# A change to a kernel

A Trainium2 kernel in raw Bass. Each change is traced through the code before it is run; then its result is given, and at the end why.

## The inputs

From the reference program:

~~~python
D_MODEL = 1024
BATCH = 1
SEQ = 1024
DEPTH = 2
GRID_W = 64
N_HEADS = 16
HEAD_DIM = D_MODEL // N_HEADS
NA_ROWS = 8
NA_COLS = 16
NA_QCOLS = NA_COLS
NA_KCOLS = 2 * NA_COLS
GQA_KV_HEADS = 4
GQA_GROUP = N_HEADS // GQA_KV_HEADS
Q_BLOCK = 128
ROPE_THETA = 10000.0
ROPE_PAIRS = HEAD_DIM // 4
N_GROUPS = 4
EXPERTS_PER_GROUP = 8
N_EXPERTS = N_GROUPS * EXPERTS_PER_GROUP
TOP_K = 2
D_EXPERT = D_MODEL // 2
MOE_BLOCK = 128
N_MIXERS = 2
N_NA_LAYERS = (DEPTH + 1) // 2
N_GQA_LAYERS = DEPTH // 2
DEEPNORM_ALPHA = (2 * DEPTH) ** 0.25
DEEPNORM_BETA = (8 * DEPTH) ** -0.25
ADA_INIT = 0.2
LN_EPS = 1e-5
RMS_EPS = 1e-6
DEPTH_2 = 1
CHUNK = 64
MLA_WIDTH = D_MODEL // 2
MLA_V_DIM = 64
MLA_HEADS = MLA_WIDTH // MLA_V_DIM
MLA_QK_NOPE = 64
MLA_QK_ROPE = 32
MLA_Q_RANK = D_MODEL // 4
MLA_KV_RANK = D_MODEL // 8
GDN_WIDTH = D_MODEL // 4
GDN_HEAD_DIM = 64
GDN_HEADS = GDN_WIDTH // GDN_HEAD_DIM
GDN_CONV = 4
POOL_WIDTH = D_MODEL - MLA_WIDTH - GDN_WIDTH
POOL_GROUPS = 4
def setup_inputs(seed=0):
    out = dict(first_inputs(seed))
    for name, value in second_inputs(seed + 1).items():
        if name != "x":
            out[name + "_2"] = value
    return out
def setup_inputs(seed=0):
    import zlib
    import numpy as np
    out = dict(_drawn_inputs(seed))
    spreads = {}
    factors = {'ada_b': 3.514,
     'na_rpb': 5.571,
     'gqa_q_norm': 8.0,
     'gqa_k_norm': 8.0,
     'moe_b_group': 5.332,
     'moe_b_expert': 4.68,
     'mla_q_norm_2': 8.0,
     'mla_kv_norm_2': 7.638,
     'gdn_a_log_2': 3.067,
     'gdn_out_norm_2': 19.689,
     'pool_scale_2': 10.57,
     'router_b_group_2': 28.07,
     'router_b_expert_2': 6.434}
    for name, (base, spread) in spreads.items():
        noise = np.random.default_rng([zlib.crc32(name.encode()), seed]).standard_normal(out[name].shape)
        drawn = base * np.exp(spread * noise) if base else spread * noise
        out[name] = __import__('jax').numpy.asarray(drawn.astype(out[name].dtype))
    for name, factor in factors.items():
        out[name] = (out[name] * factor).astype(out[name].dtype)
    return out
~~~

## The kernel

This version passes the check below. Parts that the changes do not touch are left out, as marked.

~~~python
import math
from contextlib import ExitStack
import numpy as np
import concourse.bass as bass
from concourse import mybir
P = 128
F32 = mybir.dt.float32
I32 = mybir.dt.int32
U32 = mybir.dt.uint32
ALU = mybir.AluOpType
ACT = mybir.ActivationFunctionType
AX = mybir.AxisListType
ds = bass.ds
S = 1024
D = 1024
TILES = S // P
GRID_W = 64
HEAD = 64
# ... lines 19 to 26 left out
FULL_BIAS = 15 * GRID_W
INNER_BIAS = 9 * GRID_W
class Stage:
# ... lines 30 to 36 left out
    def sb(self, name, shape, dt=F32):
        return self.stack.enter_context(self.nc.sbuf_tensor(f"{self.name}_{name}", shape, dt))
    def ps(self, name, shape, dt=F32):
        return self.stack.enter_context(self.nc.psum_tensor(f"{self.name}_{name}", shape, dt))
    def sem(self, name):
        self.sems.append(self.nc.alloc_semaphore(f"{self.name}_{name}"))
        return self.sems[-1]
    def credit(self, pool, sems, source):
        spare = self.sb("spare", [1, 16])
        for sem in sems:
# ... lines 47 to 51 left out
        if error[0] is None:
            self.nc.clear_and_free_semaphores(self.sems)
            self.nc.all_engine_barrier()
        return self.stack.__exit__(*error)
def held(eng, marks, sem, value):
    eng.wait_ge(sem, value)
    eng.sem_inc(marks, 1)
def keep_clock(pe, bank, ident, count):
    wide = ident[:, :].unsqueeze(1).to_broadcast([P, 4, P])
    for _ in range(count):
        pe.matmul(bank[:, :].rearrange("p (m n) -> p m n", n=P), ident[:, :], wide, start=True, stop=True)
class Room:
    def __init__(self, flat):
        self.flat, self.used = flat, 0
    def take(self, shape):
        size = math.prod(shape[1:])
        view = self.flat[0:shape[0], self.used:self.used + size]
        self.used += size
        if len(shape) == 2:
            return view
        names = "abc"[:len(shape) - 1]
        return view.rearrange(f"p ({' '.join(names)}) -> p {' '.join(names)}", **dict(zip(names, shape[1:])))
def rows(ap):
# ... lines 75 to 102 stand in the diff
                for dst, row in ahead:
                    sp.dma_start(dst, row).then_inc(ahead_in, 16)
# ... lines 105 to 116 stand in the diff
                        for h in range(2):
# ... lines 118 to 186 stand in the diff
                def exponentials(n):
                    for h in range(2):
# ... lines 189 to 208 stand in the diff
    STEPS, ITEMS = KC * (QUARTERS - 1), 48
    H, R, C = a["na_rpb"].shape[1:]
    wv = w.rearrange("(c p) n -> p c n", p=P)
    xT = a["x_turned"].rearrange("(c p) s -> p c s", p=P)
    flat_table = table.rearrange("c h r k -> (c h r k)").rearrange("(p n) -> p n", p=P)
    with Stage(nc, name) as st:
        first_cols, ones = st.sb("first_cols", [P, 4 * KC + 1]), st.sb("ones", [P, 32])
        ccol = first_cols[:, 0:2 * KC].rearrange("p (n c) -> p n c", n=2)
        bcol, sel = first_cols[:, 2 * KC:4 * KC], first_cols[:, 4 * KC:]
        cact, col = st.sb("cact", [P, 2, KC]), st.sb("col", [P, 2 * KC])
        brow = st.sb("brow", [P, 2, CW])
        part, row = st.sb("part", [P, 2, 2 * P]), st.sb("row", [P, 2, CW])
        hT = st.sb("hT", [P, KC, S])
        wt = st.sb("wt", [P, 2, KC, CW])
        total = Room(keep["flat"]).take([P, 2, QW])
        zero = st.sb("zero", [P, flat_table.shape[1]])
        acc = [st.ps(f"acc{e}", [P, 512]) for e in range(BANKS)]
        mps, ms = [st.ps(f"mp{e}", [P, 512]) for e in range(2)], [st.ps(f"ms{e}", [P, 512]) for e in range(2)]
        mp = mps[0]
        c_in, act_done, ones_set, lifted = (st.sem(n) for n in ("c_in", "act_done", "ones_set", "lifted"))
        m_in, x_in, w0_in = ([st.sem(f"{n}{k}") for k in range(KC)] for n in ("m_in", "x_in", "w0_in"))
        x1_in = st.sem("x1_in")
        w_in = [st.sem(f"w_in{j}") for j in range(2)]
# ... lines 232 to 236 left out
        zeroed, cleared, spread = st.sem("zeroed"), st.sem("cleared"), st.sem("spread")
# ... lines 238 to 242 left out
        def first_buffer(k):
            return (qT, kT)[k // 4][:, 2 * (k % 4):2 * (k % 4) + 2].rearrange("p a n -> p (a n)").rearrange("p (c n) -> p c n", c=KC)
        def place_of(n):
            return n % 4, n % 8 // 4
        with st.block() as block:
            @block.sync
            def _(sp):
                def load_step(s):
# ... lines 251 to 255 left out
                    if k == 3:
                        if q >= 3:
                            sp.wait_ge(row_added, q - 2)
                        sp.dma_start(brow[:, q % 2], bias.rearrange("(g n) -> g n", g=4).unsqueeze(1).to_broadcast([4, 32, CW])).then_inc(brow_in[q % 2], 16)
# ... lines 260 to 277 left out
                for tile, src in keep["loads"]:
                    sp.dma_start(tile, src).then_inc(kept_in, 16)
                sp.wait_ge(kept_in, 16 * len(keep["loads"]))
            @block.gpsimd
            def _(pool):
# ... lines 283 to 292 left out
                for c in range(8):
                    pool.dma_start(table[c, :, 8:8 + R, :], a["na_rpb"][0][:, :, 7 - c:31 - c]).then_inc(spread, 16)
                pool.wait_ge(spread, 16 * 8)
                for r in range(16):
                    pool.dma_start(spread_table[8 * r:8 * r + 8, :, :], table[:, :, 15 - r:31 - r, :].rearrange("c h r k -> c h (r k)")).then_inc(spread, 16)
                for q in range(7, QUARTERS):
                    store_row(q)
                pool.wait_ge(spread, 16 * 24)
# ... lines 301 to 303 left out
            def _(pe):
# ... lines 305 to 327 left out
                def add_up(q):
# ... lines 329 to 331 left out
                    for g in range(4):
                        last = pe.matmul(mp[32 * g:32 * g + 32, :], ones[:, :], total[:, q % 2, g * CW:(g + 1) * CW], start=True, stop=True)
                    last.then_inc(row_done, 1)
                def item(n):
# ... lines 336 to 338 left out
                    pe.wait_ge(mm_cp[n % 2], (n - BANKS) // 2 + 1)
                    for k in range(KC):
                        if c < 4:
                            i, half = place_of(n)
                            if c == 0 and i == 0:
                                pe.wait_ge(h_ready, KC + k + 1)
                            last = pe.matmul(acc[n % BANKS][:, :], wt[:, c % 2, k, i * P:(i + 1) * P], hT[:, k, half * 512:(half + 1) * 512],
                                             start=k == 0, stop=k == KC - 1)
                        else:
                            t = n % 8
                            last = pe.matmul(acc[n % BANKS][:, :], hT[:, k, t * P:(t + 1) * P], wt[:, c % 2, k], start=k == 0, stop=k == KC - 1)
                    last.then_inc(mm_done, 1)
                pe.wait_ge(ones_set, 1)
                for _ in range(3):
                    pe.matmul(acc[0][0:32, :].rearrange("p (m n) -> p m n", n=32), ones[:, :], ones[:, :].unsqueeze(1).to_broadcast([P, 16, 32]),
# ... lines 354 to 359 left out
                for k in range(KC):
# ... lines 361 to 363 left out
                    by_channels(k, range(2, BANKS))
# ... lines 365 to 367 left out
                for n in range(BANKS, ITEMS):
# ... lines 369 to 371 left out
            def evacuate_item(eng, n, copy, scaled):
                c = n // 8
                eng.wait_ge(mm_done, n + 1)
                if c < 4:
                    i, half = place_of(n)
                    dst = (qT if c < 2 else kT)[:, c % 2 * 4 + i, half * 512:(half + 1) * 512]
                else:
                    if n < 34:
                        eng.wait_ge(weighed, STEPS)
                    dst = v[:, n % 8, c % 2 * 512:(c % 2 + 1) * 512]
                (scaled if c < 2 else copy)(dst, acc[n % BANKS][:, :]).then_inc(mm_cp[n % 2], 1)
            @block.scalar
            def _(act):
                copy = lambda o, i: act.activation(o, i, ACT.Copy)
                act.wait_ge(c_in, 16)
                act.activation(cact[:, :, :], ccol, ACT.Silu).then_inc(act_done, 1)
                for k in range(KC):
                    act.wait_ge(part_done, k + 1)
                    if k >= 2:
                        act.wait_ge(sum_done, k - 1)
                    copy(part[:, k % 2], mps[k % 2][:, 0:2 * P]).then_inc(part_cp, 1)
                for n in range(ITEMS):
                    if n % 2:
                        evacuate_item(act, n, copy, lambda o, i: act.activation(o, i, ACT.Copy, scale=-HEAD ** -0.5))
            @block.vector
            def _(dve):
                def weigh(s):
# ... lines 399 to 401 left out
                    if k == 0:
                        if q >= 3:
                            dve.wait_ge(row_done, q - 2)
                        dve.tensor_scalar(total[:, q % 2], mw[:, s % RING], by, None, ALU.mult).then_inc(weighed, 1)
                    else:
                        dve.wait_ge(weighed, s)
                        dve.scalar_tensor_tensor(total[:, q % 2], mw[:, s % RING], by, total[:, q % 2], ALU.mult, ALU.add).then_inc(weighed, 1)
                def move(k, half):
                    part_of = hT[:, k, half * 512:(half + 1) * 512]
# ... lines 411 to 442 left out
def neighbour_pairs(nc, name, a, spread_table, qT, kT, v, flat, ident, raw, w_out, ahead):
    H, PAIRS = 16, 8
    UNITS = PAIRS * TILES
    HALO = 3 * P
    with Stage(nc, name) as st:
# ... lines 448 to 450 left out
        biased, probs = st.sb("biased", [P, 2, 2, HALO]), spare.take([P, 4, HALO]).rearrange("p (s h) n -> p s h n", s=2)
        probsT = spare.take([P, 12, P]).rearrange("p (s h i) q -> p s h i q", s=2, h=2)
        low, total, inv = st.sb("low", [P, 2, 2]), st.sb("total", [P, 2, 2]), st.sb("inv", [P, 2, 2, HEAD])
        inv_rows = st.sb("inv_rows", [P, 2, P])
        scores = [st.ps(f"scores{s}", [P, 2, 512]) for s in range(2)]
        turn = [st.ps(f"turn{e}", [P, 512]) for e in range(2)]
# ... lines 457 to 459 left out
        s_ready, b_done, p_ready = st.sem("s_ready"), st.sem("b_done"), st.sem("p_ready")
        t_done, evac = st.sem("t_done"), [st.sem(f"evac{e}") for e in range(2)]
        r_ready, pv_done, rb_done, o_done = (st.sem(n) for n in ("r_ready", "pv_done", "rb_done", "o_done"))
# ... lines 463 to 466 left out
        with st.block() as block:
            @block.sync
            def _(sp):
                sp.dma_start(mask[:, :, :], a["na_masks"]).then_inc(m_in, 16)
                for n in range(4):
                    sp.dma_start(raw[:, 4 * n:4 * n + 4], spread_table[:, 4 * n:4 * n + 4]).then_inc(t_in[n], 16)
                sp.wait_ge(built, 2 * H)
                for dst, row in ahead:
                    sp.dma_start(dst, row).then_inc(ahead_in, 16)
                for j in range(PAIRS):
                    sp.wait_ge(s_ready, 2 * TILES * (j + 1))
                    sp.dma_start(kT[:, j], w_out[j * P:(j + 1) * P, :]).then_inc(ahead_in, 16)
                sp.wait_ge(ahead_in, 16 * (len(ahead) + PAIRS))
            @block.gpsimd
            def _(pool):
                pool.wait_ge(m_in, 16)
                by_step = lambda ap: ap.rearrange("p (d r c) -> p d r c", d=3, c=8)
                for h in range(H):
                    pool.wait_ge(t_in[h // 4], 16)
                    for i, dst in enumerate((inner, edge)):
                        pool.tensor_tensor(by_step(dst[:, h]), by_step(mask[:, i]), raw[:, h].rearrange("p (r d c) -> p d r c", d=3, c=8),
                                           ALU.subtract).then_inc(built, 1)
            @block.tensor
            def _(pe):
                def score(n):
# ... lines 492 to 495 left out
                    for h in range(2):
                        half = slice(h * HEAD, (h + 1) * HEAD)
                        last = pe.matmul(scores[s][:, h, 0:nt * P], qT[half, j, g * P:(g + 1) * P], kT[half, j, lo * P:(lo + nt) * P],
                                         start=True, stop=True)
                        last.then_inc(s_ready, 1)
                def turn_probs(n):
                    nt = keys(n)[1]
                    for h in range(2):
                        pe.wait_ge(p_ready, 2 * n + h + 1)
                        if n:
                            pe.wait_ge(evac[h], n)
                        for i in range(nt):
                            last = pe.transpose(turn[h][:, i * P:(i + 1) * P], probs[:, n % 2, h, i * P:(i + 1) * P], ident[:, :])
                        last.then_inc(t_done, 1)
                def combine(n):
                    j, s = n // TILES, n % 2
                    lo, nt, _ = keys(n)
                    if n >= 2:
                        pe.wait_ge(o_done, n - 1)
                    for e in range(2):
                        pe.wait_ge(evac[e], n + 1)
                    for i in range(nt):
                        for h in range(2):
                            pe.matmul(out[s][h * HEAD:(h + 1) * HEAD, 0:P], v[:, lo + i, j * P + h * HEAD:j * P + (h + 1) * HEAD],
                                      probsT[:, s, h, i], start=i == 0, stop=i == nt - 1)
                    pe.wait_ge(r_ready, n + 1)
                    pe.transpose(out[s][:, P:2 * P], inv[:, s].rearrange("p h w -> p (h w)"), ident[:, :]).then_inc(pv_done, 1)
# ... lines 523 to 525 left out
                for n in range(UNITS):
                    turn_probs(n)
                    if n + 2 < UNITS:
# ... lines 529 to 531 left out
                combine(UNITS - 1)
            def evacuate(eng, e, n, copy):
                nt = keys(n)[1]
                eng.wait_ge(t_done, 2 * n + e + 1)
                copy(probsT[:, n % 2, e, 0:nt].rearrange("p i q -> p (i q)"), turn[e][:, 0:nt * P]).then_inc(evac[e], 1)
            @block.vector
            def _(dve):
                def add_bias(n):
# ... lines 540 to 544 left out
                    for h in range(2):
                        dve.wait_ge(s_ready, 2 * n + h + 1)
                        dve.tensor_tensor_reduce(biased[:, s, h, 0:nt * P], scores[s][:, h, 0:nt * P], table_of[:, 2 * j + h, d0 * P:(d0 + nt) * P],
                                                 scale=1.0, scalar=3e38, op0=ALU.add, op1=ALU.min,
                                                 accum_out=low[:, s, h:h + 1]).then_inc(b_done, 1)
                def inverse(n):
                    dve.wait_ge(p_ready, 2 * n + 2)
                    dve.reciprocal(inv[:, n % 2], total[:, n % 2].unsqueeze(2).to_broadcast([P, 2, HEAD])).then_inc(r_ready, 1)
                def scaled_out(n):
                    j, g, s = n // TILES, n % TILES, n % 2
                    dve.wait_ge(rb_done, n + 1)
                    dve.tensor_tensor(qT[:, j, g * P:(g + 1) * P], out[s][:, 0:P], inv_rows[:, s], ALU.mult).then_inc(o_done, 1)
                add_bias(0)
                add_bias(1)
                for n in range(UNITS):
                    inverse(n)
                    evacuate(dve, 0, n, dve.tensor_copy)
                    if n + 2 < UNITS:
                        add_bias(n + 2)
                    if n:
                        scaled_out(n - 1)
                scaled_out(UNITS - 1)
            @block.scalar
            def _(act):
                copy = lambda o, i: act.activation(o, i, ACT.Copy)
                def exponentials(n):
                    nt, s = keys(n)[1], n % 2
                    for h in range(2):
                        act.wait_ge(b_done, 2 * n + h + 1)
                        act.activation(probs[:, s, h, 0:nt * P], biased[:, s, h, 0:nt * P], ACT.Exp, bias=low[:, s, h:h + 1], scale=-1.0,
                                       accum_out=total[:, s, h:h + 1]).then_inc(p_ready, 1)
                def spread(n):
                    s = n % 2
                    act.wait_ge(pv_done, n + 1)
                    copy(inv_rows[:, s], out[s][:, P:2 * P]).then_inc(rb_done, 1)
# ... lines 580 to 587 left out
def steps(eng, sem, base):
    count = [0]
    def step(ins):
        count[0] += 1
        ins.then_inc(sem, 1)
        eng.wait_ge(sem, base + count[0])
    return step
def last_norm(nc, name, x, given, alpha, x_out, pairs, gates, ident):
    HALF, DEEP = D // 2, 4
    with Stage(nc, name) as st:
        each = st.sb("each", [P, 2, TILES, P])
        g, b = given
        xt, first, second = (st.sb(n, [P, TILES, D]) for n in ("xt", "first", "second"))
        z, o, spare = st.sb("z", [P, DEEP, D]), st.sb("o", [P, DEEP, D]), st.sb("spare", [P, 2, D])
        warm = st.sb("warm", [P, 1])
        total, mean, square, inv, rstd = (st.sb(n, [P, TILES]) for n in ("total", "mean", "square", "inv", "rstd"))
# ... lines 604 to 607 left out
        squared, eps_added, inv_done, root_done, centred, o_done = (
            st.sem(n) for n in ("squared", "eps_added", "inv_done", "root_done", "centred", "o_done"))
        with st.block() as block:
            @block.sync
            def _(sp):
                for t in range(TILES):
                    for k, dst in enumerate((first, second)):
                        sp.dma_start(dst[:, t], pairs[k * S + t * P:k * S + (t + 1) * P, :]).then_inc(y_in[t], 16)
                    sp.dma_start(xt[:, t], x[t * P:(t + 1) * P, :]).then_inc(x_in[t], 16)
                for t in range(DEEP, TILES):
                    sp.wait_ge(o_done, t + 1)
                    sp.dma_start(x_out[t * P:(t + 1) * P, :], o[:, t % DEEP]).then_inc(o_st[t], 16)
                for t in range(TILES):
                    sp.wait_ge(o_st[t], 16)
            @block.gpsimd
            def _(pool):
                for t in range(DEEP):
                    pool.wait_ge(o_done, t + 1)
                    pool.dma_start(x_out[t * P:(t + 1) * P, :], o[:, t % DEEP]).then_inc(o_st[t], 16)
            @block.tensor
            def _(pe):
                pe.wait_ge(scaled, 1)
                for t in range(TILES):
                    if t >= DEEP:
                        pe.wait_ge(z_done, t - DEEP + 1)
                    pe.wait_ge(y_in[t], 32)
                    for n in range(2):
                        for k, src in enumerate((first, second)):
                            last = pe.matmul(y[t % DEEP][:, n * HALF:(n + 1) * HALF], each[:, k, t], src[:, t, n * HALF:(n + 1) * HALF],
                                             start=k == 0, stop=k == 1)
                    last.then_inc(y_done, 1)
            @block.scalar
            def _(act):
# ... lines 641 to 646 left out
                def spread(t):
                    act.wait_ge(mean_done, t + 1)
                    if t > 0:
                        act.wait_ge(squared, t)
                    act.activation(spare[:, 1], z[:, t % DEEP], ACT.Square, bias=mean[:, t:t + 1], accum_out=square[:, t:t + 1]).then_inc(squared, 1)
# ... lines 652 to 662 left out
            def _(dve):
# ... lines 664 to 673 left out
                def inverse(t):
                    dve.wait_ge(squared, t + 1)
                    dve.tensor_scalar(inv[:, t:t + 1], square[:, t:t + 1], 1.0 / D, LN_EPS, ALU.mult, ALU.add).then_inc(eps_added, 1)
                    dve.wait_ge(eps_added, t + 1)
                    dve.reciprocal(inv[:, t:t + 1], inv[:, t:t + 1]).then_inc(inv_done, 1)
# ... lines 679 to 697 left out
def norm_qkv(nc, name, x, given, alpha, x_out, pairs, gates, w, q_gain, k_gain, a, qT, kT, v, scale):
    KC, HALF, TURN, HQ, HK = D // P, D // 2, 2, 16, 4
    NH = HQ + HK
    W, QKW = w.shape[1], NH * HEAD
    GROUPS = W // 512
    FILLS = 5
    out_rows = x_out.rearrange("(r g c) n -> g r c n", g=TILES, c=GRID_W // TILES)
    with Stage(nc, name) as st:
        ident = a["kept_ident"]
# ... lines 707 to 711 left out
        bn, mv, inv, rstd = st.sb("bn", [P, 2, 2, 6]), st.sb("mv", [P, 2, 2]), st.sb("inv", [P, 2]), st.sb("rstd", [P, 2])
# ... lines 713 to 717 left out
        turn = [st.ps(f"turn{j}", [P, 512]) for j in range(TURN)]
# ... lines 719 to 722 left out
        turned, evac, mm_done, qkv_cp, squared = (st.sem(n) for n in ("turned", "evac", "mm_done", "qkv_cp", "squared"))
# ... lines 724 to 727 left out
        parts = ((0, HQ), (HQ, NH))
        fills = {}
# ... lines 730 to 733 left out
        with st.block() as block:
# ... lines 735 to 754 left out
            def _(pool):
                for t in range(2, TILES):
                    pool.wait_ge(x_ready, t - 1)
                    pool.wait_ge(x_st[t % 2], 16 * (t // 2))
                    for k, dst in enumerate((z, y2)):
                        pool.dma_start(dst[:, t % 2], pairs[k * S + t * P:k * S + (t + 1) * P, :]).then_inc(later_in[t % 2], 16)
            @block.tensor
            def _(pe):
                def fill(key, sources):
                    f = fills[key]
                    if f >= TURN:
                        pe.wait_ge(evac, f - TURN + 1)
                    for i, src in enumerate(sources):
                        last = pe.transpose(turn[f % TURN][:, i * P:(i + 1) * P], src, ident[:, :])
                    last.then_inc(turned, 1)
# ... lines 770 to 800 left out
            def _(act):
# ... lines 802 to 813 left out
                def spread_qk(t):
                    cols = slice(t * P, (t + 1) * P)
                    for n in range(3):
                        f = fills["qk", t, n]
                        act.wait_ge(turned, f + 1)
                        src = turn[f % TURN][:, :].rearrange("p (k s) -> p k s", k=4)
# ... lines 820 to 928 left out
def norm_mix(nc, name, x, given, alpha, x_out, pairs, gates, room, w, q_gain, kv_gain, w_uq, w_ukv, a, padded, qT, kT, v, scale):
    KC, HALF, TURN, MH, DK = D // P, D // 2, 2, 8, 96
    RQ, RKV, RR = 256, 128, 32
    LAT = RQ + RKV + RR
    W = w.shape[1]
# ... lines 934 to 936 left out
    with Stage(nc, name) as st:
        ident = a["kept_ident"]
# ... lines 939 to 944 left out
        bn, mv, inv, rstd = st.sb("bn", [P, 2, 2, 6]), st.sb("mv", [P, 2, 2]), st.sb("inv", [P, 2]), st.sb("rstd", [P, 2])
# ... lines 946 to 953 left out
        turn = [st.ps(f"turn{j}", [P, 512]) for j in range(TURN)]
# ... lines 955 to 959 left out
        turned, evac, mm_done, pr_cp, lat_cp, summed = (st.sem(n) for n in ("turned", "evac", "mm_done", "pr_cp", "lat_cp", "summed"))
        lv, lat_root, lat_ready, up_done, up_cp, qv, q_ready = (st.sem(n) for n in ("lv", "lat_root", "lat_ready", "up_done", "up_cp", "qv", "q_ready"))
        pr_st, zeroed, z_st, blank = st.sem("pr_st"), st.sem("zeroed"), st.sem("z_st"), st.sem("blank")
        half = lambda u, f: u[..., f * (RR // 2):(f + 1) * (RR // 2)]
        fills = {("h", 0, 0): 0, ("h", 0, 1): 1}
# ... lines 965 to 968 left out
        with st.block() as block:
# ... lines 970 to 998 left out
            def _(pool):
                pool.memset(zero[:, :], 0.0).then_inc(zeroed, 1)
                pool.memset(latn[:, :], 0.0).then_inc(blank, 1)
                for t in range(2, TILES):
                    pool.wait_ge(x_ready, t - 1)
                    pool.wait_ge(x_st[t % 2], 16 * (t // 2))
                    for k, dst in enumerate((z, y2)):
                        pool.dma_start(dst[:, t % 2], pairs[k * S + t * P:k * S + (t + 1) * P, :]).then_inc(later_in[t % 2], 16)
            @block.tensor
            def _(pe):
                def fill(key, sources):
                    f = fills[key]
                    if f >= TURN:
                        pe.wait_ge(evac, f - TURN + 1)
                    for i, src in enumerate(sources):
                        last = pe.transpose(turn[f % TURN][:, i * P:(i + 1) * P], src, ident[:, :])
                    last.then_inc(turned, 1)
# ... lines 1016 to 1230 left out
def latent_attention(nc, name, qT, kT, v_dram, ident, ahead, *, heads, dk, taps, shifted):
    PAIRS = heads // 2
    UNITS = PAIRS * TILES
    TURN = 3
    first, fills = [], 0
# ... lines 1236 to 1239 left out
    with Stage(nc, name) as st:
        v = st.sb("v", [P, TILES, heads * HEAD])
        probs = st.sb("probs", [P, 2, 2, S])
        probsT = st.sb("probsT", [P, 2, 2, TILES, P])
        top = st.sb("top", [P, 2, 2])
        total = st.sb("total", [P, 2, 2])
        inv = st.sb("inv", [P, 2, 2, HEAD])
        inv_rows = st.sb("inv_rows", [P, P])
        scores = [st.ps(f"scores{h}", [P, S]) for h in range(2)]
        turn = [st.ps(f"turn{b}", [P, 512]) for b in range(TURN)]
        out = st.ps("out", [P, 512])
        v_in, ahead_in = st.sem("v_in"), st.sem("ahead_in")
        s_ready, masked, max_ready, p_ready = st.sem("s_ready"), st.sem("masked"), st.sem("max_ready"), st.sem("p_ready")
        t_done = st.sem("t_done")
        evac = [st.sem(f"evac{e}") for e in range(2)]
# ... lines 1255 to 1258 left out
        r_ready, pv_done, rb_done, o_done = st.sem("r_ready"), st.sem("pv_done"), st.sem("rb_done"), st.sem("o_done")
        def evacuated(eng, fill):
            eng.wait_ge(evac[fill % 2], fill // 2 + 1)
# ... lines 1262 to 1264 left out
        with st.block() as block:
            @block.sync
            def _(sp):
                sp.dma_start(v[:, :, :], rows(v_dram)).then_inc(v_in, 16)
                for dst, src in ahead:
                    sp.dma_start(dst, src).then_inc(ahead_in, 16)
                for t in range(2, TILES):
                    sp.wait_ge(convolved, t - 1)
                    for s in range(GDN_TAPS):
                        sp.dma_start(xt[:, t % 2, s], padded[t * P + s:(t + 1) * P + s, at_taps:at_taps + 3 * GDN_W]).then_inc(taps_in[t % 2], 16)
                sp.wait_ge(ahead_in, 16 * len(ahead))
                for j in range(2):
                    sp.wait_ge(taps_in[j], 16 * GDN_TAPS * (TILES // 2 - 1))
            @block.tensor
            def _(pe):
# ... lines 1280 to 1290 left out
                def turn_probs(n, i):
                    h, g, count = turns(n)[i]
                    f = first[n] + i
                    if g == 0:
                        pe.wait_ge(p_ready, 2 * n + h + 1)
                    if f >= TURN:
                        evacuated(pe, f - TURN)
                    for m in range(count):
                        last = pe.transpose(turn[f % TURN][:, m * P:(m + 1) * P], probs[:, n % 2, h, (4 * g + m) * P:(4 * g + m + 1) * P], ident[:, :])
                    last.then_inc(t_done, 1)
# ... lines 1301 to 1324 left out
            def evacuate_probs(eng, e, n, copy):
                for i, (h, g, count) in enumerate(turns(n)):
                    f = first[n] + i
                    if f % 2 == e:
                        eng.wait_ge(t_done, f + 1)
                        copy(probsT[:, n % 2, h, 4 * g:4 * g + count].rearrange("p k q -> p (k q)"), turn[f % TURN][:, 0:count * P]).then_inc(evac[e], 1)
            @block.gpsimd
            def _(pool):
                pool.wait_ge(ahead_in, 16 * len(ahead))
                for t in range(TILES):
# ... lines 1335 to 1340 left out
                    for s in range(1, GDN_TAPS):
                        pool.wait_ge(weighted, 6 * t + 3 + s if s > 1 else 6 * t + 4)
                        done = pool.tensor_tensor(homes[t], homes[t], xt[:, j, s], ALU.add)
# ... lines 1344 to 1353 left out
                def inverse(n):
                    dve.wait_ge(p_ready, 2 * n + 2)
                    dve.reciprocal(inv[:, n % 2], total[:, n % 2].unsqueeze(2).to_broadcast([P, 2, HEAD])).then_inc(r_ready, 1)
                def scaled_out(n):
                    j, t = n // TILES, n % TILES
                    dve.wait_ge(rb_done, n + 1)
                    dve.tensor_tensor(qT[:, 2 * j, t * P:(t + 1) * P], out[:, 0:P], inv_rows[:, :], ALU.mult).then_inc(o_done, 1)
# ... lines 1361 to 1380 left out
                def spread(n):
                    act.wait_ge(pv_done, n + 1)
                    if n:
                        act.wait_ge(o_done, n)
                    copy(inv_rows[:, :], out[:, P:2 * P]).then_inc(rb_done, 1)
# ... lines 1386 to 1398 left out
    sources = row(mod, part), ln_g.partition_broadcast(P), ln_b.partition_broadcast(P), row(mod_next, part_next), row(mod_next, part_next + 1)
    return list(zip(given, sources)) + [(wr, w_router.rearrange("(c p) n -> p c n", p=P))]
def out_norm(nc, name, weight_of, wr, given, x, alpha, x_out, h_out, keep, srcT, place=lambda k: k, room=None, x_room=None):
    KC, HALF, TURN = D // P, D // 2, 3
# ... lines 1403 to 1405 left out
        ident, lg = keep["ident"], keep["raw"]
        xt = st.sb("xt", [P, TILES, D]) if x_room is None else x_room.rearrange("p (t n) -> p t n", t=TILES)
        z, xn, h = (st.sb(n, [P, 2, D]) for n in ("z", "xn", "h"))
        bn, mv, inv, rstd = st.sb("bn", [P, 2, 2, 6]), st.sb("mv", [P, 2, 2]), st.sb("inv", [P, 2]), st.sb("rstd", [P, 2])
        hT = st.sb("hT", [P, 2, KC, P]) if room is None else room[:, 0:2, :].rearrange("p j (k s) -> p j k s", k=KC)
        acc = [st.ps(f"acc{j}", [P, D]) for j in range(2)]
        turn = [st.ps(f"turn{j}", [P, 512]) for j in range(TURN)]
        lp = st.ps("lp", [P, 512])
        x_in = [st.sem(f"x_in{j}") for j in range(2)]
        turned, evac, mm_done, l_done, l_cp = (st.sem(n) for n in ("turned", "evac", "mm_done", "l_done", "l_cp"))
# ... lines 1416 to 1419 left out
        order, fills = [], {}
# ... lines 1421 to 1426 left out
            def _(sp):
                sp.dma_start(xt[:, 0:2], rows(x)[:, 0:2]).then_inc(x_in[0], 16)
                sp.dma_start(xt[:, 2:], rows(x)[:, 2:]).then_inc(x_in[1], 16)
                for t in range(TILES):
                    sp.wait_ge(h_ready, t + 1)
                    sp.dma_start(h_out[t * P:(t + 1) * P, :], h[:, t % 2]).then_inc(h_st[t % 2], 16)
                    sp.wait_ge(x_ready, t + 1)
                    sp.dma_start(x_out[t * P:(t + 1) * P, :], xn[:, t % 2]).then_inc(x_st[t % 2], 16)
                for j in range(2):
                    sp.wait_ge(x_st[j], 16 * TILES // 2)
                    sp.wait_ge(h_st[j], 16 * TILES // 2)
# ... lines 1438 to 1476 left out
                def evacuate(t):
                    for c in range(2):
                        f = fills[t, c]
                        act.wait_ge(turned, f + 1)
                        copy(hT[:, t % 2, 4 * c:4 * c + 4], turn[f % TURN][:, :].rearrange("p (k s) -> p k s", k=4)).then_inc(evac, 1)
# ... lines 1482 to 1569 left out
        first, last = {}, {}
        for n, (_, parts) in enumerate(self.blocks):
# ... lines 1572 to 1585 left out
        free, uses, before = [-1] * slots, [0] * slots, [None] * slots
# ... lines 1587 to 1597 left out
def mixture(nc, name, keep, bt, constants, h, wg, wu, wd, pairs, layer, row_table, gate_row, ahead, layout):
    F = wg.shape[-1]
    KC, FC = D // P, F // P
    UNIT = KC * F
    RING, SPILL_BLOCKS, TURNS = layout.slots, layout.spill, layout.spill // GROUP
    G, E, T, X = N_GROUPS, PER_GROUP, TILES, N_EXPERTS
    by_expert = lambda w: w.rearrange("l e (p c) f -> (l e) p (c f)", p=P)
    sources = {"g": by_expert(wg), "u": by_expert(wu), "d": by_expert(wd)}
# ... lines 1606 to 1613 left out
    DEEP = 4 if layout.joint else 3
    ident, cst, raw, tok_id = (keep[n] for n in ("ident", "cst", "raw", "tok_id"))
    with Stage(nc, name) as st:
        sb = st.sb
# ... lines 1618 to 1630 left out
        first, best = listed("first", [P, T, E]), [in_hid(f"best{k}", [P, T]) for k in range(2)]
# ... lines 1632 to 1634 left out
        both, upto, sums = listed("both", [P, T, X]), listed("upto", [P, T, X]), in_hid("sums", [P, X])
# ... lines 1636 to 1645 left out
        pl, ps, turns = sb("pl", [1, X], U32), sb("ps", [1, SPILL_BLOCKS], U32), sb("turns", [1, 1], U32)
# ... lines 1647 to 1653 left out
        turn = [st.ps(f"turn{b}", [P, 512]) for b in range(2)]
# ... lines 1655 to 1667 left out
        done = {m_: st.sem(f"{m_}_done") for m_ in ("u", "d")}
# ... lines 1669 to 1675 left out
        half = [slice(0, 4), slice(4, 8)]
# ... lines 1677 to 1699 left out
        at = {}
# ... lines 1701 to 1730 left out
                    step(dve.tensor_tensor(both[:, :, :].rearrange("p t (g e) -> p t g e", g=G), chosen, by_group(first[:, :, :]), ALU.mult), "both")
# ... lines 1732 to 2186 left out
GDN_TAPS = 4
GDN_HELD = {"early": [11776], "z": [TILES, GDN_W], "square": [6, P], "small": [8, 64], "ab": [TILES, 2 * GDN_H], "al": [GDN_H], "dtb": [GDN_H], "og": [64]}
def gdn_loads(held, padded, first, first_ab, first_z, conv_w, a_log, dt_bias, out_gain, a):
    W, H = GDN_W, GDN_H
# ... lines 2191 to 2200 left out
def gdn_views(held, flat):
    W = GDN_W
# ... lines 2203 to 2208 left out
def gdn(nc, name, padded, first, a, mixT, room, flat_room, held, past_keys, keys, dec, pooled, w_pool, ahead):
    H, W = GDN_H, GDN_W
    G, STEPS = len(POOL_WINDOWS), TILES // 2
    HALF = TILES // 2
    LEVELS = 6
    N = 2 * TILES
    C = 64
    with Stage(nc, name) as st:
        sb = st.sb
# ... lines 2218 to 2226 left out
        X, XT, tt = (mid[:, n * 2048:(n + 1) * 2048].rearrange("p (n w) -> p n w", w=C) for n in range(3))
        osq = mid[:, 0:2048].rearrange("p (t n) -> p t n", t=TILES)
        KQT = keys[:, 0:4096].rearrange("p (n w) -> p n w", w=2 * C)
        kT = keys[:, 4096:6144].rearrange("p (n w) -> p n w", w=P)
# ... lines 2231 to 2236 left out
        dec, at = dec.rearrange("p (n w) -> p n w", w=C), past_keys[:, 6:8, :].rearrange("p h (n w) -> p (h n) w", w=C)
# ... lines 2238 to 2245 left out
        ident = a["kept_ident"]
# ... lines 2247 to 2252 left out
        ms, inv, rn = (spot(2 * n, 2) for n in range(3))
        ms2, inv2, rn2 = (spot(n, 1) for n in range(6, 9))
        ps = st.ps("ps", [P, 8, 512])
        su_v, su_a, su_p, dec_ready, gl_ready, z_ready = (st.sem(n) for n in ("su_v", "su_a", "su_p", "dec_ready", "gl_ready", "z_ready"))
        silu_done, squared, summed = (st.sem(n) for n in ("silu_done", "squared", "summed"))
        inv_ready, rn_ready, normed, kb_ready, scaled = (st.sem(n) for n in ("inv_ready", "rn_ready", "normed", "kb_ready", "scaled"))
        turned, turns_copied, atqk_done, at_ready, qk_ready = (st.sem(n) for n in ("turned", "turns_copied", "atqk_done", "at_ready", "qk_ready"))
        pair = lambda n: [st.sem(f"{n}{f}") for f in range(2)]
        e_ready, t_done, tt_ready, x_done, xt_done, x_ready, xt_ready = (
            pair(n) for n in ("e_ready", "t_done", "tt_ready", "x_done", "xt_done", "x_ready", "xt_ready"))
        uw_done, uw_v, uw_a, mq_done, mt_ready, qt_ready = (pair(n) for n in ("uw_done", "uw_v", "uw_a", "mq_done", "mt_ready", "qt_ready"))
        s_done, s_ready = pair("s_done"), pair("s_ready")
# ... lines 2265 to 2269 left out
        o_done, o_sq, o_sum, o_inv, o_rn, o_scaled, out_ready = (
            st.sem(n) for n in ("o_done", "o_sq", "o_sum", "o_inv", "o_rn", "o_scaled", "out_ready"))
# ... lines 2272 to 2278 left out
        half = lambda c: slice(c * C, (c + 1) * C)
# ... lines 2280 to 2282 left out
        TURN_BANK = {"k": ((0, 3), (6, 7)), "q": ((2, 5), (0, 3)), "kb": ((1, 4), (2, 1))}
# ... lines 2284 to 2560 left out
            def _(pool):
                pool.wait_ge(z_ready, 1)
                pool.wait_ge(uw_done[0], 1)
                pool.tensor_tensor(heads(z[:, :, :]).rearrange("p t h w -> p (t h) w"), z[:, :, :].rearrange("p t (h w) -> p (t h) w", w=C),
                                   each(og[:, :], TILES * H), ALU.mult).then_inc(z_ready, 1)
# ... lines 2566 to 2772 left out
    half = HEAD // 4
    inv = f32(10000.0) ** (-np.arange(half, dtype=f32) / f32(half))
    grid = np.stack([t // GRID_W, t % GRID_W], axis=-1).astype(f32)[:, :, None] * inv
# ... lines 2776 to 2839 left out
        keep = {"ident": tile("ident", [P, P]), "cst": tile("cst", [P, a["moe_const"].shape[1]]),
                "tok_id": tile("tok_id", [P, 2, TILES], U32), "gates": tile("gates", [P, 2, TILES]), "flat": tile("flat", [P, 43 * P])[:, :], "raw": tile("raw", [P, TILES, N_GROUPS + N_EXPERTS]),
                "bias": [tile(f"bias{i}", [P, N_GROUPS + N_EXPERTS]) for i in range(3)]}
        stages(nc, a, out, keep)
def stages(nc, a, out, keep):
# ... lines 2845 to 2892 left out
    RQ, RKV, RR, MH, NOPE = 256, 128, 32, 8, 64
# ... lines 2894 to 2902 left out
    with nc.sbuf_tensor("mixT", [P, D // P, S], F32) as mixT:
        with nc.sbuf_tensor("k2", [P, MH, S], F32) as k2:
# ... lines 2905 to 2907 left out
            with ExitStack() as around:
# ... lines 2909 to 2914 left out
                keys, dec = (around.enter_context(nc.sbuf_tensor(f"gdn_{n}", [P, size], F32)) for n, size in (("keys", 6144), ("dec", 2048)))
# ... lines 2916 to 2949 left out
~~~

## The check

Each version is built for the chip and then run in the instruction-level simulator with its race detector on. The run must end, and the outputs must be finite and agree with the reference within bounds. A version can fail by a data race, a semaphore race, a deadlock, NaN or inf, wrong values, a read of memory that it has not written, or a refusal by the build. The simulator fills memory that was never written with NaN and refuses most reads of bytes that still belong to an earlier tile.

## Change 1, to the kernel above

~~~diff
--- before.py
+++ after.py
@@ -75,28 +75,30 @@
     return ap.rearrange("(t p) n -> p t n", p=P)
 def pair_attention(nc, name, qT, kT, v, oT, ident, ahead, *, heads, kv_heads):
     PAIRS, SHARE = heads // 2, heads // kv_heads
-    UNITS = PAIRS * TILES
-    TURN = 3
+    UNITS, HALF = PAIRS * TILES, S // 2
     natural = oT.rearrange("p j (r g c) -> p j g r c", g=TILES, c=GRID_W // TILES)
     with Stage(nc, name) as st:
         probs = st.sb("probs", [P, 2, 2, S])
-        probsT = st.sb("probsT", [P, 2, 2, TILES, P])
+        probsT = st.sb("probsT", [P, 2, 2 * TILES * P])
+        parts = st.sb("parts", [P, 2, 2])
         top = st.sb("top", [P, 2, 2])
         total = st.sb("total", [P, 2, 2])
-        inv = st.sb("inv", [P, 2, 2, HEAD])
-        inv_rows = st.sb("inv_rows", [P, P])
+        inv = st.sb("inv", [P, 2, 2])
         scores = [st.ps(f"scores{h}", [P, S]) for h in range(2)]
-        turn = [st.ps(f"turn{b}", [P, 512]) for b in range(TURN)]
+        turn = [st.ps(f"turn{b}", [P, 512]) for b in range(3)]
         out = st.ps("out", [P, 512])
         ahead_in = st.sem("ahead_in")
-        s_ready, max_ready, p_ready = st.sem("s_ready"), st.sem("max_ready"), st.sem("p_ready")
-        t_done = st.sem("t_done")
-        evac = [st.sem(f"evac{e}") for e in range(2)]
-        r_ready, pv_done, rb_done, o_done = st.sem("r_ready"), st.sem("pv_done"), st.sem("rb_done"), st.sem("o_done")
-        def evacuated(eng, fill):
-            eng.wait_ge(evac[fill % 2], fill // 2 + 1)
-        def first_fill(n):
-            return 4 * n
+        s_half, s_ready, part_max, max_ready, p_ready = (st.sem(n) for n in ("s_half", "s_ready", "part_max", "max_ready", "p_ready"))
+        inv_ready, n_ready = st.sem("inv_ready"), st.sem("n_ready")
+        t_done, evac_v, evac_s = st.sem("t_done"), st.sem("evac_v"), st.sem("evac_s")
+        pv_done, o_done = st.sem("pv_done"), st.sem("o_done")
+        FILLS = ((turn[0], 0, 0, 4), (turn[1], 0, 4, 4), (turn[2], 0, 8, 4), (out, P, 12, 3), (turn[0], 0, 15, 1))
+        BY_ACT, BY_DVE = (0, 3), (1, 2, 4)
+        def copied(eng, n, fills):
+            for done, mine in ((evac_s, BY_ACT), (evac_v, BY_DVE)):
+                count = sum(f in fills for f in mine)
+                if count:
+                    eng.wait_ge(done, len(mine) * n + max(i for i, f in enumerate(mine) if f in fills) + 1)
         with st.block() as block:
             @block.sync
             def _(sp):
@@ -105,12 +107,6 @@
                 sp.wait_ge(ahead_in, 16 * len(ahead))
             @block.tensor
             def _(pe):
-                def fill(f, sources):
-                    if f >= TURN:
-                        evacuated(pe, f - TURN)
-                    for i, src in enumerate(sources):
-                        last = pe.transpose(turn[f % TURN][:, i * P:(i + 1) * P], src, ident[:, :])
-                    last.then_inc(t_done, 1)
                 def score(n):
                     j, t = n // TILES, n % TILES
                     for c in range(2):
@@ -118,69 +114,82 @@
                             half = slice(h * HEAD, (h + 1) * HEAD)
                             if c == 0 and n:
                                 pe.wait_ge(p_ready, 2 * (n - 1) + h + 1)
-                            last = pe.matmul(scores[h][:, c * 512:(c + 1) * 512], qT[half, j, t * P:(t + 1) * P],
-                                             kT[half, 2 * j // SHARE, c * 512:(c + 1) * 512], start=True, stop=True)
+                            last = pe.matmul(scores[h][:, c * HALF:(c + 1) * HALF], qT[half, j, t * P:(t + 1) * P],
+                                             kT[half, 2 * j // SHARE, c * HALF:(c + 1) * HALF], start=True, stop=True)
                             if c == 1:
                                 last.then_inc(s_ready, 1)
-                def turn_probs(n, i):
-                    h, g = i // 2, i % 2
-                    if g == 0:
-                        pe.wait_ge(p_ready, 2 * n + h + 1)
-                    fill(first_fill(n) + i, [probs[:, n % 2, h, (4 * g + m) * P:(4 * g + m + 1) * P] for m in range(4)])
+                            elif h == 0:
+                                last.then_inc(s_half, 1)
+                def turn_probs(n):
+                    if n:
+                        copied(pe, n - 1, range(5))
+                        pe.wait_ge(o_done, n - 1)
+                    for f, (bank, at, first, count) in enumerate(FILLS):
+                        if f in (0, 2):
+                            pe.wait_ge(n_ready, 2 * n + f // 2 + 1)
+                        if f == 4:
+                            copied(pe, n, (0,))
+                        for m in range(count):
+                            h, k = divmod(first + m, TILES)
+                            last = pe.transpose(bank[:, at + m * P:at + (m + 1) * P], probs[:, n % 2, h, k * P:(k + 1) * P], ident[:, :])
+                        last.then_inc(t_done, 1)
                 def combine(n):
                     kv = 2 * (n // TILES) // SHARE
                     if n:
                         pe.wait_ge(o_done, n)
-                    for i in range(4):
-                        evacuated(pe, first_fill(n) + i)
+                    copied(pe, n, range(5))
                     for k in range(TILES):
                         for h in range(2):
-                            pe.matmul(out[h * HEAD:(h + 1) * HEAD, 0:P], v[:, k, kv * HEAD:(kv + 1) * HEAD],
-                                      probsT[:, n % 2, h, k], start=k == 0, stop=k == TILES - 1)
-                    pe.wait_ge(r_ready, n + 1)
-                    pe.transpose(out[:, P:2 * P], inv[:, n % 2].rearrange("p h w -> p (h w)"), ident[:, :]).then_inc(pv_done, 1)
+                            at = (h * TILES + k) * P
+                            last = pe.matmul(out[h * HEAD:(h + 1) * HEAD, 0:P], v[:, k, kv * HEAD:(kv + 1) * HEAD],
+                                             probsT[:, n % 2, at:at + P], start=k == 0, stop=k == TILES - 1)
+                    last.then_inc(pv_done, 1)
                 score(0)
                 for n in range(UNITS):
                     if n + 1 < UNITS:
                         score(n + 1)
-                    for i in range(3):
-                        turn_probs(n, i)
+                    turn_probs(n)
                     if n:
                         combine(n - 1)
-                    turn_probs(n, 3)
                 combine(UNITS - 1)
-            def evacuate(eng, f, copy, dest):
-                eng.wait_ge(t_done, f + 1)
-                copy(dest, turn[f % TURN][:, :]).then_inc(evac[f % 2], 1)
-            def evacuate_probs(eng, n, i, copy):
-                h, g = i // 2, i % 2
-                evacuate(eng, first_fill(n) + i, copy, probsT[:, n % 2, h, 4 * g:4 * g + 4].rearrange("p k q -> p (k q)"))
+            def evacuate(eng, n, f, copy, done):
+                bank, at, first, count = FILLS[f]
+                eng.wait_ge(t_done, len(FILLS) * n + f + 1)
+                copy(probsT[:, n % 2, first * P:(first + count) * P], bank[:, at:at + count * P]).then_inc(done, 1)
             @block.vector
             def _(dve):
                 def row_max(n):
-                    for h in range(2):
-                        dve.wait_ge(s_ready, 2 * n + h + 1)
-                        dve.tensor_reduce(top[:, n % 2, h:h + 1], scores[h][:, :], AX.X, ALU.max, negate=True).then_inc(max_ready, 1)
-                def inverse(n):
-                    dve.wait_ge(p_ready, 2 * n + 2)
-                    dve.reciprocal(inv[:, n % 2], total[:, n % 2].unsqueeze(2).to_broadcast([P, 2, HEAD])).then_inc(r_ready, 1)
-                def scaled_out(n):
-                    grid = lambda u: u.rearrange("p (r c) -> p r c", c=GRID_W // TILES)
+                    dve.wait_ge(s_half, n + 1)
+                    dve.tensor_reduce(parts[:, n % 2, 0:1], scores[0][:, 0:HALF], AX.X, ALU.max).then_inc(part_max, 1)
+                    dve.wait_ge(s_ready, 2 * n + 1)
+                    dve.tensor_reduce(parts[:, n % 2, 1:2], scores[0][:, HALF:], AX.X, ALU.max).then_inc(part_max, 1)
+                    dve.wait_ge(part_max, 2 * n + 2)
+                    dve.tensor_reduce(top[:, n % 2, 0:1], parts[:, n % 2], AX.X, ALU.max, negate=True).then_inc(max_ready, 1)
+                    dve.wait_ge(s_ready, 2 * n + 2)
+                    dve.tensor_reduce(top[:, n % 2, 1:2], scores[1][:, :], AX.X, ALU.max, negate=True).then_inc(max_ready, 1)
+                def inverse(n, h):
+                    dve.wait_ge(p_ready, 2 * n + h + 1)
+                    dve.reciprocal(inv[:, n % 2, h:h + 1], total[:, n % 2, h:h + 1]).then_inc(inv_ready, 1)
+                def copy_out(n):
                     j, t = n // TILES, n % TILES
-                    dve.wait_ge(rb_done, n + 1)
-                    dve.tensor_tensor(natural[:, j, t], grid(out[:, 0:P]), grid(inv_rows[:, :]), ALU.mult).then_inc(o_done, 1)
+                    dve.wait_ge(pv_done, n + 1)
+                    dve.tensor_copy(natural[:, j, t], out[:, 0:P].rearrange("p (r c) -> p r c", c=GRID_W // TILES)).then_inc(o_done, 1)
                 row_max(0)
-                inverse(0)
+                for h in range(2):
+                    inverse(0, h)
                 for n in range(UNITS):
                     if n + 1 < UNITS:
                         row_max(n + 1)
-                    evacuate_probs(dve, n, 0, dve.tensor_copy)
-                    evacuate_probs(dve, n, 2, dve.tensor_copy)
+                    evacuate(dve, n, 1, dve.tensor_copy, evac_v)
+                    if n + 1 < UNITS:
+                        inverse(n + 1, 0)
+                    evacuate(dve, n, 2, dve.tensor_copy, evac_v)
+                    evacuate(dve, n, 4, dve.tensor_copy, evac_v)
+                    if n + 1 < UNITS:
+                        inverse(n + 1, 1)
                     if n:
-                        scaled_out(n - 1)
-                    if n + 1 < UNITS:
-                        inverse(n + 1)
-                scaled_out(UNITS - 1)
+                        copy_out(n - 1)
+                copy_out(UNITS - 1)
             @block.scalar
             def _(act):
                 copy = lambda o, i: act.activation(o, i, ACT.Copy)
@@ -189,20 +198,18 @@
                         act.wait_ge(max_ready, 2 * n + h + 1)
                         act.activation(probs[:, n % 2, h], scores[h][:, :], ACT.Exp, bias=top[:, n % 2, h:h + 1],
                                        accum_out=total[:, n % 2, h:h + 1]).then_inc(p_ready, 1)
-                def spread(n):
-                    act.wait_ge(pv_done, n + 1)
-                    if n:
-                        act.wait_ge(o_done, n)
-                    copy(inv_rows[:, :], out[:, P:2 * P]).then_inc(rb_done, 1)
                 exponentials(0)
                 for n in range(UNITS):
+                    evacuate(act, n, 0, copy, evac_s)
                     if n + 1 < UNITS:
                         exponentials(n + 1)
-                    evacuate_probs(act, n, 1, copy)
-                    if n:
-                        spread(n - 1)
-                    evacuate_probs(act, n, 3, copy)
-                spread(UNITS - 1)
+                    evacuate(act, n, 3, copy, evac_s)
+            @block.gpsimd
+            def _(pool):
+                for n in range(UNITS):
+                    for h in range(2):
+                        pool.wait_ge(inv_ready, 2 * n + h + 1)
+                        pool.tensor_scalar(probs[:, n % 2, h], probs[:, n % 2, h], inv[:, n % 2, h:h + 1], None, ALU.mult).then_inc(n_ready, 1)
 def front(nc, name, a, w, mods, table, spread_table, keep, qT, kT, v):
     KC, CW, QW, RING, BANKS, LEAD = D // P, 512, 2048, 4, 4, 2
     QUARTERS = len(mods) * (6 * D // QW)
~~~

### Trace

1. The hunks in order:
 - Allocations: `probsT` becomes flat `[P, 2, 2048]`; `parts` is added; `inv` shrinks to `[P, 2, 2]`; `inv_rows` goes; the banks stay 4 + 3 + 1 (`scores`, `turn`, `out`).
 - Semaphores: `s_half`, `part_max`, `inv_ready`, `n_ready`, `evac_v`, `evac_s` come; `evac[0..1]`, `r_ready`, `rb_done` go. `FILLS` puts fill 3 in `out` at columns 128 to 511 and fill 4 in `turn[0]`.
 - PE: `score` adds `s_half`; `turn_probs` does five fills; `combine` loses the transpose of `inv`.
 - DVE: split maximum of head 0, `[P, 1]` reciprocals, fills 1, 2, 4, and `copy_out`.
 - ACT: fills 0 and 3; `spread` goes.
 - GpSimd: a new block scales `probs` in place.

2. Score and maxima. Could DVE read a bank that PE is writing? `HALF` is 512 fp32, exactly one bank. After `s_half` the reduce reads `scores[0][:, 0:512]`; PE next writes `scores[1]`'s first bank, then `scores[0][:, 512:]`, which is another bank. The second reduce waits `s_ready >= 2n+1`, the c=1, h=0 matmul; PE then writes only `scores[1]`, and DVE takes that after `2n+2`. The next `score(n+1)` waits `p_ready` 2n+1 and 2n+2, and ACT reached those only after `max_ready`. Closed.

3. `parts`. The combining reduce reads what DVE has just written, and the Trainium skill's VectorE page says a same-engine read after write needs a semaphore. `dve.wait_ge(part_max, 2 * n + 2)` supplies it: n=0 gives 2, n=1 gives 4, and two increments are made per unit. Reuse of slot n%2 at n+2 follows `s_half` n+3, hence `p_ready` for n+1, hence `max_ready` for n+1 and the earlier reads. The same chain covers `top`. Closed.

4. Normalisation. `inverse(n, h)` waits `p_ready >= 2n+h+1`, so ACT's `total[h]` has landed. GpSimd waits `inv_ready >= 2n+h+1` and scales 1024 columns of SBUF; no PSUM operand is touched, and the `[P, 1]` scalar is fp32. PE waits `n_ready` 2n+1 before f=0 and 2n+2 before f=2. Fills 0 and 1 hold chunks 0 to 7 (h=0), fills 2 to 4 hold 8 to 15 (h=1). Each row is divided by its sum before the transpose, so the unscaled `copy_out` gives the same quotient. Values close.

5. Reuse of `probs`, `inv`, `total`. `exponentials(n+1)` writes slot (n+1)%2, last used by unit n-1. ACT has first passed `evacuate(act, n, 0)`, that is `t_done >= 5n+1`. The TensorE page says matmuls complete in program order, so all transposes of n-1 are over, and through `n_ready` so are GpSimd's writes and its reads of `inv`. DVE's `inverse(n+1, 0)` stands behind `t_done >= 5n+2`. Closed.

6. Evacuation counts. ACT increments `evac_s` for fills 0, 3: 2n+1, 2n+2. DVE increments `evac_v` for 1, 2, 4: 3n+1 to 3n+3. `copied(pe, n, range(5))` gives 2n+2 and 3n+3; `copied(pe, n, (0,))` gives 2n+1 and skips `evac_v`, since its count is 0. Fill 4 therefore rewrites `turn[0]` only after fill 0 is read. `probsT` slot n%2 is rewritten after `t_done` of unit n, and `combine(n-2)` precedes those transposes on PE. Closed.

7. Deadlock? At n=0, PE runs score 0 and score 1; ACT does exp 0; DVE does both inverses; GpSimd gives `n_ready` 1, 2. Fills 0 to 3 go out, `evac_s` reaches 1, and fill 4 goes. ACT does exp 1, which needs row_max(1), the first DVE item of the trip; then fill 3. DVE's `inverse(1, 0)` needs only exp(1, 0), after fill 0. At n=5, `turn_probs` waits `evac_s >= 10`, `evac_v >= 15`, `o_done >= 4`: all produced in the n=4 trips, whose `copy_out(3)` waits `pv_done >= 4` from the `combine(3)` issued there. The last `combine(UNITS-1)` waits `o_done >= UNITS-1`, which `copy_out(UNITS-2)` gives in the last trip. No cycle.

8. The `out` bank. `out` is `[P, 512]` fp32, 2 KiB, one bank, on all four quadrants. It has four users: PE transposes of fill 3 (columns 128:512), ACT's read of them, PE's `combine` matmuls (0:128), and DVE's `copy_out` (0:128). Before fill 3 of unit n, PE waits `o_done >= n-1`, so `copy_out(n-2)` is over, and `copied(pe, n-1, range(5))` ends ACT's read of n-1. That side is guarded.

9. Is ACT's read of fill 3 of n ordered against `combine(n-1)`? PE at n=1: `turn_probs(1)` ends with fill 4, which waited only `evac_s >= 3` (fill 0 of unit 1). Then `combine(0)` waits `copied(pe, 0, range(5))`: `evac_s >= 2`, `evac_v >= 3`; for n-1=0 there is no `o_done` wait. All of that is already met. It writes `out[h * HEAD:..., 0:P]` 16 times. ACT at n=1, after fill 0, runs both `exponentials(2)` and then `evacuate(act, 1, 3)`, which waits `t_done >= 9` and raises `evac_s` to 4. Nothing makes PE wait for 4 before `combine(0)`; it is next asked for by `turn_probs(2)`. In the other direction ACT waits no `pv_done`; its longest chain is `max_ready` for unit 2, from `score(2)`. `score(2)` is issued after `combine(0)` on PE! So does ACT's order protect the read?

10. Checking that: trip n of PE issues `score(n+1)` before `turn_probs(n)` and `combine(n-1)`. At n=1 the score issued is `score(2)`, first of the trip, before `combine(0)`. The remark at the end of step 9 is wrong: `exponentials(2)` needs nothing from `combine(0)`. ACT's read of `out[:, 128:512]` and PE's write of `out[:, 0:128]` are unordered both ways.

11. The columns are disjoint, so does it matter? The PSUM page says any two engines on one bank and quadrant at once collide, disjoint columns included, and that guarding must go by bank. The 16 matmuls touch all four quadrants, as ACT's read does. The clash can occur at every n from 1 to UNITS-1.

12. A second pair: `copy_out(n-1)` on DVE waits `pv_done >= n` and reads `out[:, 0:P]`, while ACT's fill 3 of n may still be reading the same bank. Neither waits for the other; read against read also collides by that page.

13. The rest: the flags on `out` are safe, since PE completes the fill 3 transposes before the accumulation starts, and the two heads write different quadrants. `natural[:, j, t]` is 16 by 8 per partition, matching the 128 columns. SBUF use falls.

14. Weighing: data dependences, counts and values all hold. The one fault is the shared `out` bank, with PE's `combine(n-1)` unordered against ACT's fill 3 read first at n=1, and the DVE read after it. The forecast is a PSUM bank conflict reported as a race; the remaining doubt is whether the detector catches accesses to disjoint columns of one bank.

Verdict before the run: it fails with a data race (chance of passing: 24 in 100).

### Result

The version failed with a data race.

~~~text
PsumBankConflict: PSUM bank conflict (core 0): Activation READ(gqa_out) and the earlier PE WRITE(gqa_out) both use PSUM bank 7, partitions 0-31, and nothing orders them: the earlier instruction is PE instruction #3730 and engine Activation is only synchronized with PE instructions through #3720.
Prior Instruction I-10805 :  PE Matmult out=[dt.float32@gqa_out_set:[[512, 64], [1, 128]]] in=[dt.float32@gqa_probsT_set+512:[[4096, 128], [1, 128]], dt.float32@v1_set+1024:[[2048, 128], [1, 64]]] start_tensor_calc=False stop_tensor_calc=False tile_size=(128, 64) tile_position=(0, 0) 
Current Instruction I-15043 : ACT Activation wait:S[gqa_t_done]>=9 out=[dt.float32@gqa_probsT_set+3584:[[4096, 128], [1, 384]]] in=[dt.float32@gqa_out_set+128:[[512, 128], [1, 384]], 0, 1, 0] func=ActivationFunctionType.Copy  update:S[gqa_evac_s]++1
~~~

## Trying a fix

Steps 10 to 12 found this: Activation's fill 3 read for n=1 (`gqa_t_done` >= 9, `gqa_out` from 128) and PE's `combine(0)` write share PSUM bank 7. `combine` must wait for the next unit's fill 3 copy; `pv_done` then orders `copy_out` too.

~~~diff
--- before.py
+++ after.py
@@ -139,4 +139,6 @@
                         pe.wait_ge(o_done, n)
                     copied(pe, n, range(5))
+                    if n + 1 < UNITS:
+                        copied(pe, n + 1, (3,))
                     for k in range(TILES):
                         for h in range(2):
~~~

Before `combine(n)` PE now waits `evac_s >= 2(n+1)+2`, so ACT has left `out`, and DVE follows through `pv_done`. The new risk is a cycle, but ACT reaches that copy after `exponentials(n+2)`, whose `score(n+2)` PE issued first in the same trip, and nothing there needs `combine(n)`. The last unit skips the wait. A fault that the first one hid remains possible, though the other banks and slots count out as guarded. Chance of passing: 88 in 100.

The patched version passed the check.

The pass confirms that the race is gone and that the waits end; the patched version was not run on a chip. The patch cures the fault by ordering ACT's copy before PE's write. It gives up the overlap of `combine(n)` with `exponentials(n + 2)` and fill 3 of unit n+1. "`combine` must wait" is too strong: fill 3 could instead go to `turn[0]` after fill 0's copy, if fill 4, which uses the same bank, then waits for fill 3's copy.

## Why change 1 failed

The deciding rule is that two engines in one PSUM bank and quadrant need an order even on disjoint columns; the PSUM page states it. Before the change ACT also read `out`, but only in `spread`, and `pv_done`, `rb_done` and `o_done` took PE, ACT and DVE through the bank in turn. On hardware overlapping accesses can end with status 1004 and mostly wrong data in the read.

The trace in hindsight. Steps 9 to 11 decided it, with the right pair, units and waits (`evac_s` 3 passed, 4 not awaited). Step 9 ends falsely: "`score(2)` is issued after `combine(0)` on PE!" Step 10 corrects this.

The message settles the doubt in step 14: the detector does report disjoint columns of one bank, here 0 to 127 against 128 to 511.

Step 12's second pair, `copy_out(n-1)` on DVE against ACT's fill 3 of unit n, follows from the code but is not in the message. The patched version orders it too: PE waits for ACT's copy before `combine(n-1)`, and DVE waits for that `combine` through `pv_done`. No deciding step rested on left-out lines.

To carry over. When a change parks extra data in the free columns of a PSUM bank, list every engine that uses that bank and check that waits order each pair of accesses by different engines that share a quadrant, whatever the columns, across the iterations that overlap in the pipeline.
